# A change to a kernel

A Trainium2 kernel in raw Bass. Each change is traced through the code before it is run; then its result is given, and at the end why.

## The inputs

From the reference program:

~~~python
D_MODEL = 1024
BATCH = 1
SEQ = 256
DEPTH = 4
N_MIXERS = 3
N_LAYERS_A = (DEPTH + 2) // 3
N_LAYERS_B = (DEPTH + 1) // 3
N_LAYERS_C = DEPTH // 3
A_HEADS = 8
A_DK = 128
A_DV = 128
A_QK_W = A_HEADS * A_DK
A_V_W = A_HEADS * A_DV
A_CONV = 4
A_CHUNK = 64
A_IN_W = 2 * A_QK_W + 2 * A_V_W + 2 * A_HEADS
B_DH = 64
B_HEADS = D_MODEL // (2 * B_DH)
B_BLOCK = 128
REL_BUCKETS = 32
REL_MAX_DIST = 128
C_CHUNK = 128
C_HALF = 2 * D_MODEL
C_GROUPS = 8
C_GW = C_HALF // C_GROUPS
N_EXPERTS = 16
N_GROUPS = 4
EXPERTS_PER_GROUP = N_EXPERTS // N_GROUPS
TOP_K = 2
D_EXPERT = 512
DN_ALPHA = (2 * DEPTH) ** 0.25
DN_BETA = (8 * DEPTH) ** -0.25
EPS = 1e-5
kernel_name = "hybrid_deltanet_diffattn_gmlp_groupmoe"
_drawn_inputs = setup_inputs
def setup_inputs(seed: int = 0) -> dict:
    key = jax.random.key(seed)
    ks = iter(jax.random.split(key, 40))
    f32 = jnp.float32
    def nrm(shape, scale):
        return jax.random.normal(next(ks), shape, f32) * scale
    def gain(shape):
        return 1.0 + nrm(shape, 0.02)
    nA, nB, nC = N_LAYERS_A, N_LAYERS_B, N_LAYERS_C
    a_decay = jax.random.uniform(next(ks), (nA, A_HEADS), f32, 1.0, 16.0)
    dt = jnp.exp(jax.random.uniform(next(ks), (nA, A_HEADS), f32, math.log(1e-3), math.log(1e-1)))
    return {
        "x": nrm((BATCH, SEQ, D_MODEL), 1.0),
        "ln_mix_g": gain((DEPTH, D_MODEL)),
        "ln_mix_b": nrm((DEPTH, D_MODEL), 0.02),
        "ln_ffn_g": gain((DEPTH, D_MODEL)),
        "ln_ffn_b": nrm((DEPTH, D_MODEL), 0.02),
        "a_w_in": nrm((nA, D_MODEL, A_IN_W), D_MODEL ** -0.5),
        "a_conv": nrm((nA, A_CONV, 2 * A_QK_W + A_V_W), A_CONV ** -0.5),
        "a_a_log": jnp.log(a_decay),
        "a_dt_bias": dt + jnp.log(-jnp.expm1(-dt)),
        "a_norm_g": gain((nA, A_DV)),
        "a_w_out": nrm((nA, A_V_W, D_MODEL), A_V_W ** -0.5 * DN_BETA),
        "b_w_in": nrm((nB, D_MODEL, 3 * D_MODEL), D_MODEL ** -0.5),
        "b_lambda": nrm((nB, 4, B_DH), 0.1),
        "b_norm_g": gain((nB, 2 * B_DH)),
        "b_w_out": nrm((nB, D_MODEL, D_MODEL), D_MODEL ** -0.5 * DN_BETA),
        "rel_bias": nrm((REL_BUCKETS, B_HEADS), 0.2),
        "c_w_in": nrm((nC, D_MODEL, 2 * C_HALF), D_MODEL ** -0.5),
        "c_ln_g": gain((nC, C_HALF)),
        "c_ln_b": nrm((nC, C_HALF), 0.02),
        "c_w_s": nrm((nC, C_GROUPS, C_CHUNK, C_CHUNK), C_CHUNK ** -0.5),
        "c_b_s": gain((nC, C_GROUPS, C_CHUNK)),
        "c_w_out": nrm((nC, C_HALF, D_MODEL), C_HALF ** -0.5 * DN_BETA),
        "w_router": nrm((D_MODEL, N_EXPERTS), D_MODEL ** -0.5),
        "router_bias": nrm((N_EXPERTS,), 0.01),
        "e_w1": nrm((DEPTH, N_EXPERTS, D_MODEL, D_EXPERT), D_MODEL ** -0.5),
        "e_w3": nrm((DEPTH, N_EXPERTS, D_MODEL, D_EXPERT), D_MODEL ** -0.5),
        "e_w2": nrm((DEPTH, N_EXPERTS, D_EXPERT, D_MODEL), D_EXPERT ** -0.5 * DN_BETA),
    }
def setup_inputs(seed=0):
    import zlib
    import numpy as np
    out = dict(_drawn_inputs(seed))
    spreads = {}
    factors = {'a_norm_g': 2.977, 'b_norm_g': 3.091, 'c_ln_g': 21.365, 'c_ln_b': 46.419, 'c_b_s': 14.085}
    for name, (base, spread) in spreads.items():
        noise = np.random.default_rng([zlib.crc32(name.encode()), seed]).standard_normal(out[name].shape)
        drawn = base * np.exp(spread * noise) if base else spread * noise
        out[name] = __import__('jax').numpy.asarray(drawn.astype(out[name].dtype))
    for name, factor in factors.items():
        out[name] = (out[name] * factor).astype(out[name].dtype)
    return out
~~~

## The kernel

This version passes the check below. Parts that the changes do not touch are left out, as marked.

~~~python
import math
from contextlib import ExitStack
import concourse.bass as bass
from concourse import mybir
F32 = mybir.dt.float32
ACT = mybir.ActivationFunctionType
ALU = mybir.AluOpType
AX = mybir.AxisListType.X
P = 128
D = 1024
SEQ = 256
TT = SEQ // P
KC = D // P
# ... lines 14 to 16 left out
E = 16
GROUPS = 4
# ... lines 19 to 22 left out
EPS = 1e-5
L2EPS = 1e-6
BIG = 1e30
# ... lines 26 to 33 stand in the diff
TOEP = 384
C_ID, C_NEG, C_LV, C_IDC, C_CUM, C_BLK, C_TRI, C_CD = 0, 128, 192, 576, 640, 768, 896, 1024
C_IOTA = C_CD + 2 * E
# ... lines 37 to 43 stand in the diff
ALL_KINDS = tuple(i % 3 for i in range(DEPTH))
class Turns:
    def __init__(self):
        self.count = [0] * 8
        self.at = {}
    def take(self, bank, *key):
        self.at[key] = (bank, self.count[bank])
# ... lines 51 to 57 stand in the diff
        units.append((src, last))
    def heads_out(i, w_out):
        for tt in range(TT):
            for g in range(2):
                turns.take(2 + g, "oT", i, tt, g)
        for nh in range(2):
# ... lines 64 to 70 left out
    for i, kind in enumerate(kinds):
# ... lines 72 to 155 left out
        if with_moe:
            turns.take(2, "rtq", i)
            turns.take(0, "rt", i)
# ... lines 159 to 164 stand in the diff
            for k in range(KC):
                turns.take(k, "ht", 2 * i + 2, k)
    return turns.at, units
def trunk(nc, w, out, kinds=ALL_KINDS, with_moe=True):
    at, units = plan(kinds, with_moe, w)
    n_layers = len(kinds)
    with ExitStack() as ctx:
        def sb(name, shape):
            return ctx.enter_context(nc.sbuf_tensor(name, shape, F32))
        def sem(name):
            return ctx.enter_context(nc.semaphore(name))
        ring = [sb(f"ring{s}", [P, 8, 512]) for s in range(SLOTS)]
        H = sb("H", [P, TT, D])
        HT = sb("HT", [P, KC, SEQ])
        gB = sb("gB", [P, D])
        bB = sb("bB", [P, D])
        K_ = sb("consts_sb", [P, C_SB])
        ident = K_[:, C_ID:C_ID + P]
        neg_mask = K_[:, C_NEG:C_NEG + CHUNK]
        ident_chunk = K_[:, C_IDC:C_IDC + CHUNK]
        cum = K_[:, C_CUM:C_CUM + P]
        blk = K_[:, C_BLK:C_BLK + P]
# ... lines 187 to 192 stand in the diff
        mixrows = work[0:2 * DEPTH, 17408:18432]
        lncols = sb("lncols", [P, P])
        convrows = gB[0:96, P:3 * P].rearrange("p (a b) -> p a b", a=2)
# ... lines 196 to 212 left out
        mv = sb("mv", [P, TT, 2])
        rs = sb("rs", [P, 4, TT])
        placed = sb("placed", [P, TT, 2, PASSES * (E + 2)])
# ... lines 216 to 221 stand in the diff
        ssq = sb("ssq", [P, 4, TT, HEADS])
        lm = sb("lm", [P, 8])
        sm = sb("sm", [P, HEADS, 8])
        def view(lo, a, b):
            return work[:, lo:lo + a * b].rearrange("p (a b) -> p a b", a=a)
# ... lines 227 to 231 left out
        EGB, S = view(15360, HEADS, P), view(16384, HEADS, P)
# ... lines 233 to 251 left out
        def chunked(ps):
            return ps.rearrange("p (a b) -> p a b", b=CHUNK)
        bq, bk = view(0, HEADS, SEQ), view(2048, HEADS, SEQ)
        TB = work[:, 8192:8192 + HEADS * TOEP].rearrange("p (h k) -> p h k", h=HEADS)
        TBr = work[:, 15360:18432]
        flip = work[:, 11264:11392]
        L = [work[:, 11264 + 768 * n:11264 + 768 * n + 768].rearrange("p (m k) -> p m k", m=2) for n in range(2)]
        PA = [work[:, 12800 + 384 * n:12800 + 384 * n + 384] for n in range(2)]
        PT = [work[:, 13568 + 384 * n:13568 + 384 * n + 384] for n in range(2)]
        bO = view(14336, HEADS, SEQ)
        Vb = view(6144, TT, D)
        bOT = view(4096, HEADS, SEQ)
# ... lines 264 to 271 left out
        iota2 = K_[:, C_IOTA:C_IOTA + 2 * CAP]
        XH = view(0, TT, D)
        rt = view(8192, 8, TT * E)
        rg = view(8448, 8, TT * GROUPS)
        pairs = work[:, 8704:9216]
        sel, selgT = view(2048, TT, 2 * CAP), work[:, 2560:2816]
        x_ = view(2816, KC, 2 * CAP)
        sil = [work[:, 3840:4352], work[:, 6784:7296]]
        h_ = [work[:, 4352:4864], work[:, 7296:7808]]
        hT = [view(4864, 4, CAP), view(7808, 4, CAP)]
        y_ = work[:, 5120:6144]
# ... lines 283 to 288 stand in the diff
        slot_in = [sem(f"slot_in{s}") for s in range(SLOTS)]
        params_in = sem("params_in")
# ... lines 291 to 298 left out
        toep_in = sem("toep_in")
# ... lines 300 to 304 left out
        h_ready = sem("h_ready")
        mask_ready = sem("mask_ready")
        sel_ready = sem("sel_ready")
        spread_set = sem("spread_set")
# ... lines 309 to 314 stand in the diff
        silu_qkv = sem("silu_qkv")
        squares = sem("squares")
# ... lines 317 to 348 left out
        v_chain = sem("v_chain")
        a_chain = sem("a_chain")
        p_chain = sem("p_chain")
        class Chain:
            def __init__(self, eng, s):
                self.eng, self.s, self.n = eng, s, 0
            def then(self, ins):
                ins.then_inc(self.s, 1)
                self.n += 1
            def wait(self):
                self.eng.wait_ge(self.s, self.n)
            def link(self, ins):
                self.then(ins)
                self.wait()
        def wait_data(eng, *key):
            b, n = at[key]
            eng.wait_ge(filled[b], n + 1)
            return bank[b]
        def wait_copy(eng, *key):
            b, n = at[key]
            eng.wait_ge(drained[b], n + 1)
        def reads(j, tt, c, hg):
            return 6 * j + 2 * (2 * tt + c - 1) + hg + 1
        def emptied(ins, *key):
            ins.then_inc(drained[at[key][0]], 1)
# ... lines 374 to 377 left out
        def _(sp):
            def load(s, src):
                sp.dma_start(ring[s][:, :, :] if len(src.shape) == 3 and src.shape[1] == 8
                             else ring[s][:, :, :].rearrange("p a b -> p (a b)").rearrange("p (m n) -> p m n", m=4), src).then_inc(slot_in[s], 16)
# ... lines 382 to 385 left out
            def release(last):
                if last[0] == "moe":
                    _, i, p, q = last
                    if (p, q) == (E // 2 - 1, 5):
                        sp.wait_ge(filled[4], at[("moe", i)][4] + E // 2)
                    else:
                        sp.wait_ge(weights_read, (STEPS * (E // 2) - 1) * i + STEPS * p + FREED[q])
                else:
                    b, n = at[last]
                    sp.wait_ge(filled[b], n + 1)
            def expert_of(i, p, q):
                j, part = ((0, 0), (0, 1), (1, 0), (1, 1), (0, 2), (1, 2))[q]
                return expert_src(i, p * 2 + j, part)
            for tt in range(TT):
                sp.dma_start(H[:, tt, :], w["x"][0, tt * P:(tt + 1) * P, :]).then_inc(x_ready[tt], 16)
# ... lines 401 to 547 left out
        def _(act):
# ... lines 549 to 601 left out
            def delta(i, j, nn):
# ... lines 603 to 619 left out
                def tap(c):
# ... lines 621 to 625 left out
                    else:
                        dst = vT[:, c - 16, :]
# ... lines 628 to 711 left out
                def scale_state(tt, c):
                    before = (0, 0) if c else (0, 1)
                    for hg in range(2):
                        act.wait_ge(state_read, reads(j, tt, c, hg))
                        wait_copy(act, "su", i, *before, hg)
# ... lines 717 to 724 left out
            def attention(i, j):
# ... lines 726 to 731 left out
                def v_in(tt, nh):
                    emptied(a(Vb[:, tt, nh * 512:(nh + 1) * 512], wait_data(act, "v", i, tt, nh)[:, :], ACT.Copy), "v", i, tt, nh)
                for h in range(HEADS + 2):
# ... lines 735 to 747 left out
                    if h >= 2:
                        g = h - 2
                        emptied(a(bO[:, g, :], wait_data(act, "ob", i, g)[:, 0:SEQ], ACT.Copy), "ob", i, g)
            def gmlp(i, j):
# ... lines 752 to 756 left out
                for u in (4, 5, 6, 7, 0, 1, 2, 3):
                    for tt in range(TT):
                        ps = wait_data(act, "z", i, u, tt)
                        dst = v_[:, tt, (u - 4) * 512:(u - 3) * 512] if u >= 4 else u_[:, tt, u * 512:(u + 1) * 512]
# ... lines 761 to 766 left out
            def toeplitz():
                act.wait_ge(rel_out, 16)
                act.dma_start(flip, w["consts"][:, C_FLIP:C_ALL]).then_inc(toep_in, 16)
                for lo, n, off in ((0, P, P), (P, SEQ, 0)):
                    act.dma_start(TBr.rearrange("p (h k) -> p h k", h=HEADS)[:, :, lo:lo + n],
                                  bass.AP(tensor=scratch.tensor, offset=off, ap=[[1, P], [TOEP, HEADS], [1, n]])).then_inc(toep_in, 16)
            def experts(i):
                ahead(ACT.Exp)
                emptied(a(logitT, wait_data(act, "rtq", i)[:, 0:SEQ], ACT.Copy), "rtq", i)
# ... lines 776 to 782 stand in the diff
                        act.wait_ge(filled[b], it * 3 + (first[b] + 1))
                        a(sil[j][CAP:, :], bank[b][0:CAP, :], ACT.Silu).then_inc(silu_h, 1)
                        with act.If(counted[j] > CAP):
# ... lines 786 to 811 stand in the diff
            nn = 0
            for i, kind in enumerate(kinds):
                j = kinds[:i].count(kind)
# ... lines 815 to 836 left out
        def _(dve):
# ... lines 838 to 849 left out
            def block_stats(X, tt, b):
                own.then(v.bn_stats(stats[:, tt, 6 * b:6 * b + 6], X[:, tt, b * 512:(b + 1) * 512]))
            def aggregate(ts, blocks):
                nonlocal rsq
                own.wait()
# ... lines 855 to 870 left out
            def normalise(phase, tt):
                for kh in range(2):
                    dst = src = H[:, tt, kh * 512:(kh + 1) * 512]
                    if phase % 2:
                        dst = XH[:, tt, kh * 512:(kh + 1) * 512].rearrange("t (k p) -> t k p", p=P)
                        src = H[:, tt, :].rearrange("t (p k) -> t k p", k=KC)[:, 4 * kh:4 * kh + 4, :]
                    v.tensor_scalar(dst, src, mv[:, tt, 0:1], rs[:, 3, tt:tt + 1], ALU.subtract, ALU.mult).then_inc(xhat_ready, 1)
            def layer_norm(phase):
                rstd(2)
                if phase == last_phase:
                    dve.wait_ge(rows_in, 32 * len(phases))
                    for tt in range(TT):
                        own.then(v.scalar_tensor_tensor(H[:, tt, :], H[:, tt, :], mv[:, tt, 0:1], gB[:, :], ALU.subtract, ALU.mult))
                        own.wait()
                        v.scalar_tensor_tensor(H[:, tt, :], H[:, tt, :], rs[:, 3, tt:tt + 1], bB[:, :], ALU.mult, ALU.add).then_inc(h_ready, 1)
# ... lines 886 to 918 left out
            def delta(i, j, nn):
# ... lines 920 to 931 left out
                def conv(c):
                    ps = wait_data(dve, "conv", i, c)
                    dve.wait_ge(tap_ready, 24 * j + c + 1)
                    dst = cv[c % 4] if c < 16 else vT[:, c - 16, :]
# ... lines 936 to 942 left out
                def normed(n):
                    dve.wait_ge(rnorm, 8 * j + n + 1)
                    dst = (qT if n < 4 else kT)[:, 2 * (n % 4):2 * (n % 4) + 2, :]
# ... lines 946 to 1059 left out
                    emptied(v.tensor_copy(work[:, 8192 + n * 512:8192 + (n + 1) * 512], ps[:, :]), "flip", i, n)
# ... lines 1061 to 1089 left out
            def gmlp(i, j):
# ... lines 1091 to 1100 left out
                for tt in range(TT):
                    own.link(v.scalar_tensor_tensor(v_[:, tt, :], v_[:, tt, :], mv[:, tt, 0:1], gC, ALU.subtract, ALU.mult))
                    v.scalar_tensor_tensor(v_[:, tt, :], v_[:, tt, :], rs[:, 3, tt:tt + 1], bC, ALU.mult, ALU.add).then_inc(v_ln, 1)
# ... lines 1104 to 1114 left out
            def route(i):
                wait_copy(dve, "rt", i)
                R = [rt[:, n, :] for n in range(8)]
                V3 = lambda n: rt[:, n, :].rearrange("p (t e) -> p t e", t=TT)
# ... lines 1119 to 1121 left out
                def ranks(x, sets, outp):
# ... lines 1123 to 1130 left out
                    own.wait()
# ... lines 1132 to 1138 left out
                v.scalar_tensor_tensor(G4(7), G4(3), 2.0, rg[:, 2, :].unsqueeze(2).to_broadcast([P, TT * GROUPS, 4]), ALU.is_lt, ALU.mult).then_inc(mask_ready, 1)
# ... lines 1140 to 1150 left out
            def experts(i, nres):
                route(i)
                rank(i)
                first = at[("moe", i)]
                def columns(first_col, cap):
                    return lncols[:, first_col:first_col + KC].unsqueeze(2).to_broadcast([P, KC, cap])
                g_col, b_col = KC * i, 32 + KC * i
                iota = iota2[:, 0:CAP]
                def by_m(h):
                    return h[CAP:, :].rearrange("c (m p) -> c p m", m=4)
                def part(b):
                    tt, nh = (b - 4) // 2, (b - 4) % 2
                    return H[:, tt, nh * 512:(nh + 1) * 512]
                def pair_x(g):
                    sl = x_[:, 4 * g:4 * g + 4, :]
                    v.tensor_tensor(sl, bank[g][:, :].rearrange("p (k c) -> p k c", k=4),
                                    lncols[:, g_col + 4 * g:g_col + 4 * g + 4].unsqueeze(2).to_broadcast([P, 4, 2 * CAP]), ALU.mult).then_inc(x_scaled, 1)
                def pair_x_shift(g):
                    sl = x_[:, 4 * g:4 * g + 4, :]
                    v.tensor_tensor(sl, sl, lncols[:, b_col + 4 * g:b_col + 4 * g + 4].unsqueeze(2).to_broadcast([P, 4, 2 * CAP]),
                                    ALU.add).then_inc(drained[g], 1)
                for tt in range(TT):
                    for j in range(2):
                        ins = v.tensor_scalar(sel[:, tt, CAP * j:CAP * (j + 1)], iota, place[:, tt, j:j + 1], None, ALU.is_equal)
                ins.then_inc(sel_ready, 1)
# ... lines 1176 to 1181 stand in the diff
                        out = spread[Q * a:Q * (a + 1), :, :].rearrange("p q (n t b) -> p t q n b", t=TT, b=4)
                        ins = v.tensor_copy(out[:, :, :, :, tb], placed[Q * tb:Q * (tb + 1), :, :, a // 2:E:2])
                ins.then_inc(spread_set, 1)
                for g in range(2):
                    wait_data(dve, "first", i, g)
# ... lines 1187 to 1192 stand in the diff
                    own.then(v.tensor_tensor(H[:, tt, :].rearrange("t (p k) -> t k p", k=KC), XH[:, tt, :].rearrange("t (k p) -> t k p", k=KC),
                                             gB[:, :].rearrange("t (p k) -> t k p", k=KC), ALU.mult))
# ... lines 1195 to 1271 stand in the diff
            ps = wait_data(dve, "cols")
            v.tensor_copy(lncols[:, 64:], ps[:, 64:P])
            v.tensor_copy(lncols[:, 0:64].rearrange("p (r k) -> p k r", k=KC), ps[:, 400:464].rearrange("p (k r) -> p k r", k=KC))
# ... lines 1275 to 1279 left out
            nres = 1
            for i, kind in enumerate(kinds):
# ... lines 1282 to 1286 left out
                elif kind == 1:
# ... lines 1288 to 1291 left out
                    for tt in range(TT):
# ... lines 1293 to 1295 left out
                        own.wait()
# ... lines 1297 to 1303 left out
                dve.wait_ge(h_ready, 2 * nres)
# ... lines 1305 to 1315 left out
        def _(pe):
            mm, tr = nc.tensor.matmul, nc.tensor.transpose
            unit_n = 0
            def fill(*key):
                b, n = at[key]
                if n:
                    pe.wait_ge(drained[b], n)
                return bank[b]
            def done(ins, *key):
                ins.then_inc(filled[at[key][0]], 1)
# ... lines 1326 to 1332 left out
            def ht_chunks(phase):
                src = XH if phase % 2 else H
# ... lines 1335 to 1618 left out
            def experts(i):
# ... lines 1620 to 1632 left out
                pe.wait_ge(mask_ready, i + 1)
                mask = [rt[:, 7, tt * E:(tt + 1) * E] for tt in range(TT)]
# ... lines 1635 to 1645 stand in the diff
                    return head, ins
                def up(b, x, w1, w3, later=None, then=None):
                    for k in range(KC):
                        if later is not None and k == then[0]:
                            later(*then[1:])
                        for lo, wt in ((0, w1), (CAP, w3)):
                            ins = mm(bank[b][lo:lo + CAP, :], x[:, k, :], wt[:, k, :], start=k == 0, stop=k == KC - 1, skip_group_check=True)
                            head = ins if k + lo == 0 else head
                    return head, ins
                def turn(b, columns, h):
                    for n, tile in enumerate(columns):
                        tr(bank[b][:, n * P:(n + 1) * P], tile, ident)
                    for m in range(4):
                        c = SEQ + m * CAP
                        ins = tr(bank[b][:, c:c + CAP], h[CAP:, m * P:(m + 1) * P], ident[CAP:, CAP:])
                        head = ins if m == 0 else head
                    return head, ins
                def down(b, h, w2):
                    for m in range(4):
                        for nh in range(2):
                            ins = mm(bank[b][nh * CAP:(nh + 1) * CAP, :], h[:, m, :], w2[:, m, nh * 512:(nh + 1) * 512],
                                     start=m == 0, stop=m == 3, skip_group_check=True)
# ... lines 1668 to 1695 stand in the diff
                            with pe.Fori(1, PASSES) as n:
                                with pe.If(counted[j] > n * CAP):
# ... lines 1698 to 1730 stand in the diff
                        free(2 + j, 2)
                        head, tail = down(2 + j, hT[j], w2)
# ... lines 1733 to 1755 stand in the diff
            pe.wait_ge(ident_in, 16)
            ht_chunks(0)
# ... lines 1758 to 1788 left out
def constants():
# ... lines 1790 to 1810 left out
    mine, other = np.arange(4)[:, None], np.arange(4)[None, :]
    c[:, C_CD:C_CD + E] = (other < mine).reshape(1, E)
# ... lines 1813 to 1818 stand in the diff
        "a_w_out", "b_w_in", "b_lambda", "b_norm_g", "b_w_out", "rel_bias", "c_w_in", "c_ln_g", "c_ln_b", "c_w_s",
        "c_b_s", "c_w_out", "w_router", "router_bias", "e_w1", "e_w3", "e_w2"]
# ... lines 1821 to 1833 left out
~~~

## The check

Each version is built for the chip and then run in the instruction-level simulator with its race detector on. The run must end, and the outputs must be finite and agree with the reference within bounds. A version can fail by a data race, a semaphore race, a deadlock, NaN or inf, wrong values, a read of memory that it has not written, or a refusal by the build. The simulator fills memory that was never written with NaN and refuses most reads of bytes that still belong to an earlier tile.

## Change 1, to the kernel above

~~~diff
--- before.py
+++ after.py
@@ -26,8 +26,11 @@
 LEVELS = 6
 CAP = 64
 PASSES = SEQ // CAP
-PASS_STEPS = 13
-PAIR_TURNS = (1, 1, 3, 3, 1, 1, 1, 1)
+PASS_STEPS = 10
+GATHER_STEPS = 3
+PAIR_TURNS = (0, 0, 3, 3, 1, 1, 1, 1)
+CG_BANKS = (4, 5, 6, 7, 0, 1, 4, 5)
+XC = 2 * SEQ + CAP
 FREED = (1, 1, 2, 2, 3, 4)
 STEPS = 4
 REL_BUCKETS = 32
@@ -37,7 +40,8 @@
 C_FOLD = C_IOTA + 2 * CAP
 C_SLOT = C_FOLD + E
 Q = 32
-C_SB = C_SLOT + Q
+C_CHUNK = C_SLOT + Q
+C_SB = C_CHUNK + 2 * SEQ // CAP
 C_OH = C_SB
 C_FLIP = C_OH + TOEP
 C_ALL = C_FLIP + P
@@ -51,7 +55,7 @@
         self.count[bank] += 1
     def loop(self, key, per_pass, passes):
         self.at[key] = list(self.count)
-        self.count = [c + n * passes - (b < 2) for b, (c, n) in enumerate(zip(self.count, per_pass))]
+        self.count = [c + n * passes for c, n in zip(self.count, per_pass)]
 def plan(kinds, with_moe, w):
     turns, units = Turns(), []
     def unit(src, last):
@@ -159,6 +163,8 @@
             turns.take(1, "rank", i)
             for n in range(2):
                 turns.take(n, "first", i, n)
+            for k in range(KC):
+                turns.take(CG_BANKS[k], "cg", i, k)
             turns.loop(("moe", i), PAIR_TURNS, E // 2)
             units.append(("moe", i))
         if i < len(kinds) - 1:
@@ -187,6 +193,7 @@
         tri = K_[:, C_TRI:C_TRI + P]
         slot_no = K_[:, C_SLOT:C_SLOT + Q]
         fold = K_[:, C_FOLD:C_FOLD + E]
+        chunk_base = K_[:, C_CHUNK:C_SB]
         onehot = bB[0:REL_BUCKETS + 1, 0:TOEP]
         work = sb("work", [P, 18432])
         lnrows = gB[2 * 32:, 0:P]
@@ -216,6 +223,8 @@
         place, gates = placed[:, :, 0, :], placed[:, :, 1, 0:E]
         spread = sb("spread", [P, 2, E // 2 * TT * P // Q])
         counts = ctx.enter_context(nc.sbuf_tensor("counts", [1, E], mybir.dt.int32))
+        starts = ctx.enter_context(nc.sbuf_tensor("starts", [1, E + 2], mybir.dt.int32))
+        before = sb("before", [P, 2, 8 + E])
         abr = sb("abr", [P, 8, TT, HEADS])
         gsc = sb("gsc", [P, 8, TT, HEADS])
         egl = sb("egl", [P, TT, HEADS, 2])
@@ -283,6 +292,7 @@
         m_sel, m_x = view(6144, TT, CAP), view(6272, KC, CAP)
         m_sil, m_turned, m_y = [work[:, 8704 + 512 * n:9216 + 512 * n] for n in range(3)]
         m_selg, m_h = view(10240, TT, 2 * CAP), work[:, 10496:11008]
+        xc, sel_all, slots = view(11008, KC, XC), view(15616, TT, 2 * SEQ), work[:, 16640:17152]
         bank = [ctx.enter_context(nc.psum_tensor(f"bank{b}", [P, 512], F32)) for b in range(8)]
         filled = [sem(f"filled{b}") for b in range(8)]
         drained = [sem(f"drained{b}") for b in range(8)]
@@ -309,6 +319,7 @@
         selb_step = sem("selb_step")
         silu_h = sem("silu_h")
         x_scaled = sem("x_scaled")
+        x_moved = sem("x_moved")
         baton = sem("baton")
         weights_read = sem("weights_read")
         tap_ready = sem("tap_ready")
@@ -776,7 +787,8 @@
                 emptied(a(rt[:, 0, :], wait_data(act, "rt", i)[:, 0:TT * E], ACT.Exp, scale=-1.0), "rt", i)
                 wait_copy(act, "rank", i)
                 first = at[("moe", i)]
-                def pair(it):
+                def pair(it, lead):
+                    more = GATHER_STEPS if lead else 0
                     counted = [act.value_load(counts[0:1, bass.ds(it * 2 + j, 1)], min_val=0, max_val=SEQ) for j in range(2)]
                     for j in range(2):
                         b = 2 + j
@@ -786,26 +798,31 @@
                             with act.Fori(1, PASSES) as n:
                                 with act.If(counted[j] > n * CAP):
                                     b0 = act.snap(steps_done)
-                                    act.wait_ge(baton, b0 + 5)
+                                    act.wait_ge(baton, b0 + (more + 2))
                                     a(m_sil[CAP:, :], bank[5][0:CAP, :], ACT.Silu).then_inc(baton, 1)
-                                    act.wait_ge(baton, b0 + 8)
+                                    act.wait_ge(baton, b0 + (more + 5))
                                     a(m_turned, bank[6][:, :], ACT.Copy).then_inc(baton, 1)
-                                    act.wait_ge(baton, b0 + 10)
+                                    act.wait_ge(baton, b0 + (more + 7))
                                     a(m_y, bank[7][:, :], ACT.Copy).then_inc(baton, 1)
-                                    act.reg_add(steps_done, steps_done, PASS_STEPS)
+                                    act.reg_add(steps_done, steps_done, PASS_STEPS + more)
                     for j in range(2):
                         b = 2 + j
                         act.wait_ge(filled[b], it * 3 + (first[b] + 2))
                         a(hT[j], bank[b][:, SEQ:].rearrange("p (m c) -> p m c", m=4), ACT.Copy).then_inc(drained[b], 1)
+                        if lead and j == 0:
+                            for k in range(1, KC, 2):
+                                ps = wait_data(act, "cg", i, k)
+                                c = KC * i + k
+                                emptied(a(xc[:, k, 0:2 * SEQ], ps[:, :], ACT.Identity, scale=lncols[:, c:c + 1], bias=lncols[:, c + 32:c + 33]), "cg", i, k)
                     for j in range(2):
                         b = 2 + j
                         act.wait_ge(filled[b], it * 3 + (first[b] + 3))
                         for nh in range(2):
                             ins = a(y_[CAP * j:CAP * (j + 1), nh * 512:(nh + 1) * 512], bank[b][nh * CAP:(nh + 1) * CAP, :], ACT.Copy)
                         ins.then_inc(drained[b], 1)
-                with act.Fori(0, E // 2 - 1) as it:
-                    pair(it)
-                pair(E // 2 - 1)
+                pair(0, True)
+                with act.Fori(1, E // 2) as it:
+                    pair(it, False)
             steps_done = act.alloc_register("steps_done_act")
             act.reg_mov(steps_done, 1)
             wait_copy(act, "cols")
@@ -1176,6 +1193,7 @@
                 ps = wait_data(dve, "rank", i)
                 for n in range(1, PASSES):
                     own.then(v.tensor_scalar(place[:, :, n * (E + 2):n * (E + 2) + E], place[:, :, 0:E], -1.0 * CAP * n, None, ALU.add))
+                own.then(v.tensor_copy(before[:, 0, 9:8 + E], ps[:, 2 * E:3 * E - 1]))
                 emptied(v.tensor_copy(counts[0:1, :], ps[0:1, 2 * E:3 * E]), "rank", i)
                 for a in range(4):
                     for tb in range(4):
@@ -1187,6 +1205,28 @@
                     pair_x(g)
                     dve.wait_ge(x_scaled, E * i + g + 1)
                     pair_x_shift(g)
+                own.wait()
+                for n in range(4):
+                    src, dst = before[:, n % 2, :], before[:, 1 - n % 2, :]
+                    own.link(v.tensor_tensor(dst[:, 8:], src[:, 8:], src[:, 8 - (1 << n):8 + E - (1 << n)], ALU.add))
+                offset = before[:, 0, 8:]
+                own.then(v.tensor_copy(starts[0:1, 0:E], offset[0:1, :]))
+                own.then(v.tensor_tensor(slots.rearrange("p (a b) -> p a b", b=CAP), iota.unsqueeze(1).to_broadcast([P, 2 * SEQ // CAP, CAP]),
+                                         chunk_base.unsqueeze(2).to_broadcast([P, 2 * SEQ // CAP, CAP]), ALU.add))
+                own.then(v.memset(xc[:, :, 2 * SEQ:], 0.0))
+                V3 = lambda n: rt[:, n, :].rearrange("p (t e) -> p t e", t=TT)
+                own.link(v.scalar_tensor_tensor(V3(0), place[:, :, 0:E], 1.0, offset.unsqueeze(1).to_broadcast([P, TT, E]), ALU.add, ALU.add))
+                own.link(v.tensor_tensor(rt[:, 1, :], rt[:, 0, :], rt[:, 7, :], ALU.mult))
+                own.then(v.tensor_reduce(rg[:, 0, 0:TT], V3(1), AX, ALU.max))
+                own.link(v.tensor_reduce(rg[:, 1, 0:TT], V3(1), AX, ALU.add))
+                own.link(v.tensor_tensor(rg[:, 2, 0:TT], rg[:, 1, 0:TT], rg[:, 0, 0:TT], ALU.subtract))
+                for tt in range(TT):
+                    own.link(v.tensor_scalar(sel_all[:, tt, :], slots, rg[:, 0, tt:tt + 1], None, ALU.is_equal))
+                    ins = v.scalar_tensor_tensor(sel_all[:, tt, :], slots, rg[:, 2, tt:tt + 1], sel_all[:, tt, :], ALU.is_equal, ALU.add)
+                    if tt:
+                        ins.then_inc(sel_ready, 1)
+                    else:
+                        own.then(ins)
                 dve.wait_ge(spread_set, i + 1)
                 dve.wait_ge(rows_scaled, 2 * i + 1)
                 for tt in range(TT):
@@ -1195,77 +1235,88 @@
                 own.wait()
                 for tt in range(TT):
                     v.tensor_tensor(H[:, tt, :], H[:, tt, :], bB[:, :], ALU.add).then_inc(h_ready, 1)
-                def pair(it, final):
+                def scattered(s, final):
+                    for b in range(4, 8):
+                        dve.wait_ge(drained[b], s + first[b])
+                        dve.wait_ge(filled[b], s + (first[b] + 1))
+                        v.tensor_tensor(part(b), bank[b][:, :], part(b), ALU.add).then_inc(drained[b], 1)
+                        if final:
+                            dve.wait_ge(drained[b], first[b] + E // 2)
+                            block_stats(H, (b - 4) // 2, (b - 4) % 2)
+                def pair(it, lead):
+                    more = GATHER_STEPS if lead else 0
+                    counted = [dve.value_load(counts[0:1, bass.ds(it * 2 + j, 1)], min_val=0, max_val=SEQ) for j in range(2)]
+                    def over_sel(it, j, n):
+                        b0 = dve.snap(steps_done)
+                        dve.wait_ge(baton, b0)
+                        for tt in range(TT):
+                            at_n = place[:, tt, bass.ds(n * (E + 2) + (it * 2 + j), 1)]
+                            ins = v.tensor_scalar(m_selg[:, tt, :], iota2, at_n, gates[:, tt, bass.ds(it * 2 + j, 1)], ALU.is_equal, ALU.mult)
+                            if lead:
+                                ins = v.tensor_scalar(m_sel[:, tt, :], iota, at_n, None, ALU.is_equal)
+                        if not lead:
+                            start = dve.value_load(starts[0:1, bass.ds(it * 2 + j, 1)], min_val=0, max_val=2 * SEQ - CAP)
+                            ins = v.tensor_copy(m_x, xc[:, :, bass.ds(nc.s_assert_le(start + n * CAP, 2 * SEQ), CAP)])
+                        ins.then_inc(baton, 1)
+                    def move_x(j):
+                        start = dve.value_load(starts[0:1, bass.ds(it * 2 + (2 + j), 1)], min_val=0, max_val=2 * SEQ)
+                        v.tensor_copy(x_[:, :, CAP * j:CAP * (j + 1)], xc[:, :, bass.ds(start, CAP)]).then_inc(x_moved, 1)
+                    for j in range(2):
+                        b = 2 + j
+                        with dve.If(counted[j] > CAP):
+                            over_sel(it, j, 1)
+                        dve.wait_ge(silu_h, it * 2 + (E * i + j + 1))
+                        v.tensor_tensor(by_m(h_[j]), bank[b][CAP:, :], sil[j][CAP:, :], ALU.mult).then_inc(drained[b], 1)
+                        if not lead:
+                            move_x(j)
+                        with dve.If(counted[j] > CAP):
+                            with dve.Fori(1, PASSES) as n:
+                                with dve.If(counted[j] > n * CAP):
+                                    with dve.If(n > 1):
+                                        over_sel(it, j, n)
+                                    b0 = dve.snap(steps_done)
+                                    if lead:
+                                        dve.wait_ge(baton, b0 + 2)
+                                        v.tensor_tensor(m_x, bank[4][:, :].rearrange("p (k c) -> p k c", k=KC), columns(g_col, CAP), ALU.mult).then_inc(baton, 1)
+                                        dve.wait_ge(baton, b0 + 3)
+                                        v.tensor_tensor(m_x, m_x, columns(b_col, CAP), ALU.add).then_inc(baton, 1)
+                                    dve.wait_ge(baton, b0 + (more + 3))
+                                    v.tensor_tensor(by_m(m_h), bank[5][CAP:, :], m_sil[CAP:, :], ALU.mult).then_inc(baton, 1)
+                                    dve.wait_ge(h_ready, 2 * nres)
+                                    dve.wait_ge(baton, b0 + (more + 9))
+                                    for b in range(4, 8):
+                                        ins = v.tensor_tensor(part(b), bank[b][:, :], part(b), ALU.add)
+                                    ins.then_inc(baton, 1)
+                                    dve.reg_add(steps_done, steps_done, PASS_STEPS + more)
+                    if lead:
+                        for k in range(0, KC, 2):
+                            ps = wait_data(dve, "cg", i, k)
+                            emptied(v.tensor_scalar(xc[:, k, 0:2 * SEQ], ps[:, :], lncols[:, g_col + k:g_col + k + 1],
+                                                    lncols[:, b_col + k:b_col + k + 1], ALU.mult, ALU.add), "cg", i, k)
+                        for k in range(KC):
+                            wait_copy(dve, "cg", i, k)
+                        for j in range(2):
+                            move_x(j)
+                    steps = dve.snap(steps_done)
+                    dve.wait_ge(baton, steps)
+                    if not lead:
+                        scattered(it - 1, False)
                     blocks = TT * P // Q
                     at_b = [spread[:, q, bass.ds(it * blocks, blocks)].unsqueeze(2).to_broadcast([P, blocks, Q]) for q in range(2)]
                     b3 = selb.rearrange("p (n c) -> p n c", c=Q)
                     v.tensor_tensor(b3, slot_no.unsqueeze(1).to_broadcast([P, blocks, Q]), at_b[0], ALU.is_equal).then_inc(selb_step, 1)
                     dve.wait_ge(selb_step, it * 2 + (E * i + 1))
                     v.tensor_tensor(b3, b3, at_b[1], ALU.mult).then_inc(selb_step, 1)
-                    if not final:
-                        for tt in range(TT):
-                            for j in range(2):
-                                v.tensor_scalar(sel[:, tt, CAP * j:CAP * (j + 1)], iota, place[:, tt, bass.ds(it * 2 + (j + 2), 1)], None, ALU.is_equal)
                     dve.wait_ge(selb_step, it * 2 + (E * i + 2))
                     v.transpose(selgT, selb).then_inc(sel_ready, 1)
-                    counted = [dve.value_load(counts[0:1, bass.ds(it * 2 + j, 1)], min_val=0, max_val=SEQ) for j in range(2)]
-                    def over_sel(it, j, n):
-                        b0 = dve.snap(steps_done)
-                        dve.wait_ge(baton, b0)
-                        for tt in range(TT):
-                            at_n = place[:, tt, bass.ds(n * (E + 2) + (it * 2 + j), 1)]
-                            v.tensor_scalar(m_selg[:, tt, :], iota2, at_n, gates[:, tt, bass.ds(it * 2 + j, 1)], ALU.is_equal, ALU.mult)
-                            ins = v.tensor_scalar(m_sel[:, tt, :], iota, at_n, None, ALU.is_equal)
-                        ins.then_inc(baton, 1)
-                    for j in range(2):
-                        b = 2 + j
-                        with dve.If(counted[j] > CAP):
-                            over_sel(it, j, 1)
-                        dve.wait_ge(silu_h, it * 2 + (E * i + j + 1))
-                        v.tensor_tensor(by_m(h_[j]), bank[b][CAP:, :], sil[j][CAP:, :], ALU.mult).then_inc(drained[b], 1)
-                        with dve.If(counted[j] > CAP):
-                            with dve.Fori(1, PASSES) as n:
-                                with dve.If(counted[j] > n * CAP):
-                                    with dve.If(n > 1):
-                                        over_sel(it, j, n)
-                                    b0 = dve.snap(steps_done)
-                                    dve.wait_ge(baton, b0 + 2)
-                                    v.tensor_tensor(m_x, bank[4][:, :].rearrange("p (k c) -> p k c", k=KC), columns(g_col, CAP), ALU.mult).then_inc(baton, 1)
-                                    dve.wait_ge(baton, b0 + 3)
-                                    v.tensor_tensor(m_x, m_x, columns(b_col, CAP), ALU.add).then_inc(baton, 1)
-                                    dve.wait_ge(baton, b0 + 6)
-                                    v.tensor_tensor(by_m(m_h), bank[5][CAP:, :], m_sil[CAP:, :], ALU.mult).then_inc(baton, 1)
-                                    dve.wait_ge(h_ready, 2 * nres)
-                                    dve.wait_ge(baton, b0 + 12)
-                                    for b in range(4, 8):
-                                        ins = v.tensor_tensor(part(b), bank[b][:, :], part(b), ALU.add)
-                                    ins.then_inc(baton, 1)
-                                    dve.reg_add(steps_done, steps_done, PASS_STEPS)
-                    if not final:
-                        dve.wait_ge(filled[0], it + (first[0] + 1))
-                        pair_x(0)
-                        dve.wait_ge(x_scaled, it * 2 + (E * i + 3))
-                        pair_x_shift(0)
-                    dve.wait_ge(h_ready, 2 * nres)
-                    if not final:
-                        dve.wait_ge(filled[1], it + (first[1] + 1))
-                        pair_x(1)
-                        dve.wait_ge(x_scaled, it * 2 + (E * i + 4))
-                        pair_x_shift(1)
-                    steps = dve.snap(steps_done)
-                    dve.wait_ge(baton, steps)
-                    for b in range(4, 8):
-                        dve.wait_ge(drained[b], it + first[b])
-                        dve.wait_ge(filled[b], it + (first[b] + 1))
-                        v.tensor_tensor(part(b), bank[b][:, :], part(b), ALU.add).then_inc(drained[b], 1)
-                        if final:
-                            dve.wait_ge(drained[b], first[b] + E // 2)
-                            block_stats(H, (b - 4) // 2, (b - 4) % 2)
-                with dve.Fori(0, E // 2 - 1) as it:
+                pair(0, True)
+                with dve.Fori(1, E // 2) as it:
                     pair(it, False)
-                pair(E // 2 - 1, True)
+                scattered(E // 2 - 1, True)
             steps_done = dve.alloc_register("steps_done_dve")
             dve.reg_mov(steps_done, 1)
+            own.then(v.memset(before[:, :, :], 0.0))
+            own.then(v.memset(starts[:, :], 0))
             v.memset(place[:, :, :], -1.0).then_inc(baton, 1)
             dve.wait_ge(baton, 1)
             ht_chunks(0)
@@ -1635,11 +1686,9 @@
                 mm(ps[:, 0:2 * E], tri, rt[:, 7, :], start=True, stop=False, skip_group_check=True)
                 mm(ps[:, E:3 * E], ones[:, :], mask[0].unsqueeze(1).to_broadcast([P, 2, E]), start=False, stop=False, skip_group_check=True)
                 done(mm(ps[:, 2 * E:3 * E], ones[:, :], mask[1], start=False, stop=True, skip_group_check=True), "rank", i)
-                def gather(g, later=None):
+                def gather(g):
                     for k in range(4):
                         for tt in range(TT):
-                            if later is not None and (k, tt) == (3, TT - 1):
-                                later(3, 1)
                             ins = mm(bank[g][:, k * 2 * CAP:(k + 1) * 2 * CAP], XH[:, tt, (4 * g + k) * P:(4 * g + k + 1) * P], sel[:, tt, :],
                                      start=tt == 0, stop=tt == TT - 1)
                             head = ins if k + tt == 0 else head
@@ -1668,28 +1717,67 @@
                             head = ins if m + nh == 0 else head
                     return head, ins
                 first = at[("moe", i)]
-                pe.wait_ge(sel_ready, (E // 2 + 1) * i + 1)
+                ready = (E // 2 + 2) * i
+                pe.wait_ge(sel_ready, ready + 1)
                 for g in range(2):
                     fill("first", i, g)
                     done(gather(g)[1], "first", i, g)
                 wait_copy(pe, "rank", i)
                 slot = [(unit_n + q) % SLOTS for q in range(6)]
                 loads = [(unit_n + q) // SLOTS - (slot[q] == 0) for q in range(6)]
-                def pair(it, final):
+                def scatter(s, last_wait=None):
+                    steps = pe.snap(steps_done)
+                    pe.wait_ge(baton, steps)
+                    pe.wait_ge(sel_ready, s + (ready + 3))
+                    for b in (2, 3):
+                        pe.wait_ge(drained[b], s * 3 + (first[b] + 3))
+                    for tt in range(TT):
+                        for nh in range(2):
+                            b = 4 + 2 * tt + nh
+                            pe.wait_ge(drained[b], s + first[b])
+                            if b == 7 and last_wait is not None:
+                                last_wait(3, 1)
+                            mm(bank[b][:, :], selgT[:, tt * P:(tt + 1) * P], y_[:, nh * 512:(nh + 1) * 512], start=True, stop=True).then_inc(filled[b], 1)
+                def compact():
+                    steps = pe.snap(steps_done)
+                    pe.wait_ge(baton, steps)
+                    pe.wait_ge(sel_ready, ready + 2)
+                    for k in range(KC):
+                        ps = fill("cg", i, k)
+                        for tt in range(TT):
+                            ins = mm(ps[:, :], XH[:, tt, k * P:(k + 1) * P], sel_all[:, tt, :], start=tt == 0, stop=tt == TT - 1)
+                        done(ins, "cg", i, k)
+                def pair(it, lead):
+                    more = GATHER_STEPS if lead else 0
                     counted = [pe.value_load(counts[0:1, bass.ds(it * 2 + j, 1)], min_val=0, max_val=SEQ) for j in range(2)]
                     def free(b, n):
                         pe.wait_ge(drained[b], it * PAIR_TURNS[b] + (first[b] + n))
+                    def pass_free(b):
+                        if lead:
+                            pe.wait_ge(drained[b], at[("cg", i, b - 4)][1])
+                        else:
+                            pe.wait_ge(drained[b], it + (first[b] - 1))
+                    def second_half():
+                        wait_copy(pe, "first", i, 1)
                     def weights(q):
                         pe.wait_ge(slot_in[slot[q]], it * 16 + 16 * (loads[q] + 1))
                         return ring[slot[q]]
                     def by_rows(q):
                         return weights(q)[:, :, :].rearrange("p a b -> p (a b)").rearrange("p (m n) -> p m n", m=4)
-                    free(0, 0)
+                    if lead:
+                        wait_copy(pe, "first", i, 0)
                     for j in range(2):
                         w1, w3 = weights(2 * j), weights(2 * j + 1)
                         free(2 + j, 0)
-                        head, tail = up(2 + j, x_[:, :, CAP * j:CAP * (j + 1)], w1, w3, free, (KC - 1, 2, 1) if j else (KC // 2, 1, 0))
+                        if not lead:
+                            pe.wait_ge(x_moved, it * 2 + (E * i + j - 1))
                         if j:
+                            head, tail = up(2 + j, x_[:, :, CAP:], w1, w3, free, (KC - 1, 2, 1))
+                        elif lead:
+                            head, tail = up(2 + j, x_[:, :, 0:CAP], w1, w3, second_half, (KC // 2,))
+                        else:
+                            head, tail = up(2 + j, x_[:, :, 0:CAP], w1, w3)
+                        if j or not lead:
                             head.then_inc(weights_read, 1)
                         tail.then_inc(filled[2 + j], 1)
                         with pe.If(counted[j] > CAP):
@@ -1698,33 +1786,34 @@
                                     b0 = pe.snap(steps_done)
                                     w2 = by_rows(4 + j)
                                     for b in range(4, 8):
-                                        free(b, 0)
+                                        pass_free(b)
                                     pe.wait_ge(baton, b0 + 1)
-                                    for k in range(KC):
-                                        for tt in range(TT):
-                                            ins = mm(bank[4][:, k * CAP:(k + 1) * CAP], XH[:, tt, k * P:(k + 1) * P], m_sel[:, tt, :], start=tt == 0, stop=tt == TT - 1)
-                                    ins.then_inc(baton, 1)
-                                    pe.wait_ge(baton, b0 + 4)
+                                    if lead:
+                                        for k in range(KC):
+                                            for tt in range(TT):
+                                                ins = mm(bank[4][:, k * CAP:(k + 1) * CAP], XH[:, tt, k * P:(k + 1) * P], m_sel[:, tt, :], start=tt == 0, stop=tt == TT - 1)
+                                        ins.then_inc(baton, 1)
+                                        pe.wait_ge(baton, b0 + 4)
                                     up(5, m_x, w1, w3)[1].then_inc(baton, 1)
-                                    pe.wait_ge(baton, b0 + 7)
+                                    pe.wait_ge(baton, b0 + (more + 4))
                                     turn(6, [m_selg[:, tt, :] for tt in range(TT)], m_h)[1].then_inc(baton, 1)
-                                    pe.wait_ge(baton, b0 + 9)
+                                    pe.wait_ge(baton, b0 + (more + 6))
                                     down(7, m_turned[:, SEQ:].rearrange("p (m c) -> p m c", m=4), w2)[1].then_inc(baton, 1)
-                                    pe.wait_ge(baton, b0 + 11)
+                                    pe.wait_ge(baton, b0 + (more + 8))
                                     for tt in range(TT):
                                         for nh in range(2):
                                             rr = slice(nh * CAP, (nh + 1) * CAP)
                                             ins = mm(bank[4 + 2 * tt + nh][:, :], m_turned[rr, tt * P:(tt + 1) * P], m_y[rr, :], start=True, stop=True)
                                     ins.then_inc(baton, 1)
-                                    pe.reg_add(steps_done, steps_done, PASS_STEPS)
+                                    pe.reg_add(steps_done, steps_done, PASS_STEPS + more)
                     head, tail = turn(2, [], h_[0])
                     head.then_inc(weights_read, 1)
                     tail.then_inc(filled[2], 1)
-                    if not final:
-                        pe.wait_ge(sel_ready, it + ((E // 2 + 1) * i + 2))
-                        gather(0, free)[1].then_inc(filled[0], 1)
+                    if lead:
+                        compact()
+                        free(3, 1)
                     else:
-                        free(3, 1)
+                        scatter(it - 1, free)
                     turn(3, [], h_[1])[1].then_inc(filled[3], 1)
                     for j in range(2):
                         w2 = by_rows(4 + j)
@@ -1733,23 +1822,10 @@
                         if j:
                             head.then_inc(weights_read, 1)
                         tail.then_inc(filled[2 + j], 1)
-                    if not final:
-                        head, tail = gather(1)
-                        head.then_inc(weights_read, 1)
-                        tail.then_inc(filled[1], 1)
-                    steps = pe.snap(steps_done)
-                    pe.wait_ge(baton, steps)
-                    pe.wait_ge(sel_ready, it + ((E // 2 + 1) * i + 2))
-                    free(2, 3)
-                    free(3, 3)
-                    for tt in range(TT):
-                        for nh in range(2):
-                            b = 4 + 2 * tt + nh
-                            free(b, 0)
-                            mm(bank[b][:, :], selgT[:, tt * P:(tt + 1) * P], y_[:, nh * 512:(nh + 1) * 512], start=True, stop=True).then_inc(filled[b], 1)
-                with pe.Fori(0, E // 2 - 1) as it:
+                pair(0, True)
+                with pe.Fori(1, E // 2) as it:
                     pair(it, False)
-                pair(E // 2 - 1, True)
+                scatter(E // 2 - 1)
                 unit_n += 3 * E
             steps_done = pe.alloc_register("steps_done_pe")
             pe.reg_mov(steps_done, 1)
@@ -1813,6 +1889,7 @@
     c[:, C_CD + E:C_CD + 2 * E] = (other > mine).reshape(1, E)
     c[:, C_SLOT:C_SLOT + Q] = m // Q * Q % CAP + np.arange(Q)[None, :]
     c[:, C_IOTA:C_IOTA + 2 * CAP] = np.arange(2 * CAP) % CAP
+    c[:, C_CHUNK:C_SB] = CAP * np.arange(2 * SEQ // CAP)[None, :] + 1
     c[:, C_FOLD:C_FOLD + E] = m % (2 * E) == np.arange(E)[None, :]
     return c
 _INS = ["x", "ln_mix_g", "ln_mix_b", "ln_ffn_g", "ln_ffn_b", "a_w_in", "a_conv", "a_a_log", "a_dt_bias", "a_norm_g",
~~~

### Trace

1. The hunks in order.
   - Constants: `PASS_STEPS` 13 to 10, `GATHER_STEPS=3`, `PAIR_TURNS` banks 0 and 1 to 0, `CG_BANKS`, `XC=576`, and `C_CHUNK` (8 new columns).
   - Plan: `loop` loses `-(b < 2)`; eight `cg` turns are taken.
   - Memory: `chunk_base`, `starts`, `before`, `xc`, `sel_all`, `slots`; semaphore `x_moved`.
   - ACT: baton offsets, odd `cg` evacuations, lead pair peeled first.
   - DVE: expert offsets, `sel_all`, `move_x`, `scattered`.
   - PE: `compact`, `scatter` delayed by one pair, `weights_read` moved.
   - Host constants for the chunk bases.

2. Space. `C_IOTA=1056`, `C_FOLD=1184`, `C_SLOT=1200`, `C_CHUNK=1232`, `C_SB=1240`. Growth is 32 B of constants, 72 B of `starts` and 192 B of `before`, below 400 B. The total has left-out tensors and cannot be formed. Inside `work`, `xc` spans 11008 to 15616, `sel_all` to 16640 and `slots` 16640 to 17152. The older MoE views end at 11008 (`m_h`), and `mixrows` starts at 17408. These pieces are disjoint.

3. Do the offsets come out right? `before[:,0,8]` is 0 and 9..23 receive counts 0..14 from `ps[:, 2*E:3*E-1]`. Four shifts of 1, 2, 4 and 8 read down to index 0, all memset zeros. The last step (n=3) lands in buffer 0, so `offset` is the exclusive prefix. Each step is `own.link`, so the same-engine read after write that the Trainium skill's VectorE page warns of is waited for. On the next layer `[8]` is again 0, since it summed zeros.

4. Is `sel_all` a correct permutation? `slots` holds 1..512. `place+1+offset`, times the selected mask, gives two nonzero slots per token. Max and sum minus max give both. With 256 tokens and TOP_K 2, every one of 512 columns is named once. Columns 512..575 of `xc` are memset to 0. A window that runs into the next expert reads finite data whose gate selection is zero. Nothing here is read unwritten.

5. Baton, ordinary pass: DVE 1, PE up 2, ACT (waits 2) 3, DVE (waits 3) 4, PE turn (4) 5, ACT (5) 6, PE down (6) 7, ACT (7) 8, PE (8) 9, DVE (9) 10. `PASS_STEPS=10` matches. Lead pass: 1, gather 2, scale 3, shift 4, up 5, ACT (waits 5) 6, DVE (6) 7, PE (7) 8, ACT (8) 9, PE (9) 10, ACT (10) 11, PE (11) 12, DVE (12) 13. All three engines add 13.

6. `weights_read`. The old code gave 4 per pair and 3 in the last, 31 a layer. New: the lead gives up(3), turn(2), down(3), which is 3; each later pair adds the head of up(2), so 3+7*4=31. `FREED` value 4 of pair p is now met by the head of up(2) in pair p+1. Could that need the very slot it frees? `it * 16` in `weights` means each pair reuses six slots, so q=5's slot is not needed by q=0 or q=1 of the next pair. Unit (7,5) waits `filled[4]` at `first[4]+8`, which `scatter(7)` supplies.

7. Bank turns. `cg` uses banks 4,5,6,7,0,1,4,5. Bank 4 therefore gains two turns before `first[4]`, and DVE drains k=0 and k=6. Bank 5's k=1 and k=7 are drained by ACT. Does `compact` deadlock at k=6, waiting for k=0? DVE reaches k=0 after both `h_` multiplies, whose `silu_h` depends on ups already issued. ACT reaches k=1 after `filled[2]` from turn(2), issued before `compact`. Both make progress.

8. `pass_free`: in the lead it waits for the count before each bank's first `cg` turn. At it=1 it needs `first[b]`, all `cg` drains; at it=2 `first+1`, scatter 0 drained; at it=7 `first+6`, scatter 5. Scatter it-1 is issued after the passes of pair it. No bank is overwritten while being read.

9. `sel_ready`: per layer 1 (sel), 1 (`sel_all`) and 8 transposes, 10 = `E//2+2`. Scatter s waits `ready+s+3`, so s=0 needs 3, s=3 needs 6, s=7 needs 10. The transpose of pair it overwrites `selgT` only after `scattered(it-1)` waits on all four `filled` counts. `y_` is rewritten by ACT after down, which PE issues behind scatter it-1; the skill's TensorE page states matmuls complete in order.

10. `x_moved`: 16 per layer. PE at it=1 waits `E*i+1` and `E*i+2`; at it=7, 13 and 14. The write into `x_` follows `silu_h`, so the up that read it is finished, and passes read `m_x`. At it=7 the indices are 16 and 17 of 18, zeroed at the start, so the dead move reads columns 0..63. `over_sel` runs only for counts above n*64, so start+n*64 stays below 512 and the read below 576.

11. The removed `dve.wait_ge(h_ready, 2 * nres)`: does `scattered` read H before `H + bB` lands? The two adds precede the lead's `cg` evacuations on DVE. DVE then waits on drained counts that its own later k=0..6 instructions raise, and on `selb_step`. VectorE is strict FIFO by the skill, so those increments follow the H writes. In a pass the `h_ready` wait remains. Consecutive scatters wait `drained[b] >= s+first[b]`. Closed by those waits.

12. `starts` and `counts` loads by DVE: `starts` is followed by several `own.link`, `counts` by the kept `spread_set` wait. ACT's Identity takes `lncols` columns c and c+32, matching DVE's `g_col`, `b_col`. GpSimd touches none of the PSUM reads.

13. The widened part of `work`. `toeplitz` fills `flip` (11264..11392) and `TBr` (15360..18432) by DMA behind `rel_out` only. If it runs before layer 0's experts, `xc` and `sel_all` would overwrite it. Its call site is left out. If it follows the experts on ACT, the final dead `move_x` reads 11008+576k for 64 columns: 11008..11072, 11584..11648, up to 15040..15104. These miss both targets, and earlier moves are ordered through `x_moved`, PE and `filled`. The printed lines show no fault.

14. Weighing: the counters, banks and slots agree on the first, middle and last trips. The riskiest printed access is `scattered` on H, closed by the `cg` and `selb_step` waits. The remaining doubt is the unseen user of 11008..17152. The forecast is a pass.

Verdict before the run: it passes the check (chance of passing: 77 in 100).

### Result

The version failed with a data race.

~~~text
RaceCondition: Single-core race (core 0)
WRITE(work) without proper synchronization with prior op WRITE(work) that updates toep_in to 32, but this WRITE only waited on toep_in >= 0. The prior op is SDMA packets on HWDGE queue of Activation (qActDynamicHW) engines 0,1,2,3,4,5,6,7,8,9,10,11,12,13,14,15 (#25 on engine 0).
Prior Instruction I-1057 : ACT DMACopy out=[dt.float32@work_set+15360:[[18432, 128], [384, 8], [1, 128]]] in=[dt.float32@toeplitz_rows_set+128:[[1, 128], [384, 8], [1, 128]]] queue=qActDynamicHW mode=Copy oob_is_err=True cce_op=AluOpType.bypass single_packet=False ant_dge_precooked=True  update:S[toep_in]+=16
Current Instruction I-3231 : DVE TensorTensor out=[dt.float32@work_set+16640:[[18432, 128], [1, 512]]] in=[dt.float32@consts_sb_set+1056:[[1240, 128], [0, 8], [1, 64]], dt.float32@consts_sb_set+1232:[[1240, 128], [1, 8], [0, 64]]] op=AluOpType.add  update:S[v_chain]++1
~~~

## Trying a fix

The message sets a DVE write of `slots` (work 16640, 512 columns, semaphore `v_chain`) against the earlier ACT DMA into `TBr` (work from 15360, 128 columns in each of 8 rows of 384, `toep_in` to 32). DVE waited for `toep_in` 0. The call of `toeplitz()` is left out, but likely stands before layer 0's experts, the case step 13 left open. The new line `xc, sel_all, slots = ...` occupies 11008 to 17152, so it covers `flip` and most of `TBr`. A DVE wait would only order the overwrite and lose the tables before attention. About 4224 columns outside those targets cannot hold `xc`'s 4608. The repair must issue all three DMAs after the preceding experts' last DVE use, but before attention; ACT's experts tail provides that place.

~~~diff
--- before.py
+++ after.py
@@ -777,4 +777,7 @@
                     emptied(a(uT[:, 2 * g:2 * g + 2, :], ps[:, :].rearrange("p (a b) -> p a b", a=2), ACT.Copy), "uT", i, g)
             def toeplitz():
+                if not with_moe or kinds[0] == 1:
+                    load_toeplitz()
+            def load_toeplitz():
                 act.wait_ge(rel_out, 16)
                 act.dma_start(flip, w["consts"][:, C_FLIP:C_ALL]).then_inc(toep_in, 16)
@@ -824,4 +827,7 @@
                 with act.Fori(1, E // 2) as it:
                     pair(it, False)
+                if 1 in kinds[i + 1:i + 2]:
+                    act.wait_ge(drained[7], first[7] + E // 2)
+                    load_toeplitz()
             steps_done = act.alloc_register("steps_done_act")
             act.reg_mov(steps_done, 1)
~~~

`drained[7]` reaches `first[7] + E // 2` only in `scattered(7)`, after every DVE use of the three views; DVE's earlier `cg` waits cover ACT's writes and PE's reads. `scattered(7)` needs nothing more from ACT, so the wait ends. `toep_in` still totals 48 and no space is added. The risk is a left-out reader that expects the tables before the experts finish, or another overlap that this race hid. A pass is likely. Chance of passing: 80 in 100.

The patched version deadlocked.

~~~text
DeadlockException: Deadlock detected!
simulate(): machine quiescent with 18 timeline(s) still parked — deadlock:
  core 0 I-13304: parked on SemWait { wait: SyncWait { sync_type: semaphore, id: 150, ant_name: Some("weights_read"), wait_mode: sem_ge_reg, wait_value: None, wait_reg: Some("SP_tmp_158") }, receive_overhead_ns: 0 }
  core 0 I-1478: parked on SemWait { wait: SyncWait { sync_type: semaphore, id: 102, ant_name: Some("filled2"), wait_mode: sem_ge_imm, wait_value: Some(66), wait_reg: None }, receive_overhead_ns: 8 }
  core 0 I-1480: parked on DeviceAcquire { device: Engine { engine: Activation, component: WAIT_STAGE }, role: OTHER, parts: DeviceParts { mask: 65535, mode: 0 } }
  core 0 I-4291: parked on SemWait { wait: SyncWait { sync_type: semaphore, id: 147, ant_name: Some("x_scaled"), wait_mode: sem_ge_imm, wait_value: Some(17), wait_reg: None }, receive_overhead_ns: 7 }
[cut]
~~~

### A second try, on top of the first

The run shows the first try's fault gone: no race is reported, and another fault that it hid now shows. In the printed part of the message, which is cut, `x_scaled` is awaited at 17. The only remaining wait is `dve.wait_ge(x_scaled, E * i + g + 1)`, which gives 17 at `i=1`, `g=0`. Before the change each pair but the last also called `pair_x(0)` and `pair_x(1)`, making 2 + 7*2 = 16 increments per layer. The change removed those calls, so a layer now adds 2 and the count stands at 3 here. DVE stops, and the waits for `filled2` and `weights_read` likely follow from that. The wait has to count 2 per layer. `silu_h`, `selb_step` and `x_moved` still rise by 16 and need no change.

~~~diff
--- before.py
+++ after.py
@@ -1210,5 +1210,5 @@
                     wait_data(dve, "first", i, g)
                     pair_x(g)
-                    dve.wait_ge(x_scaled, E * i + g + 1)
+                    dve.wait_ge(x_scaled, 2 * i + g + 1)
                     pair_x_shift(g)
                 own.wait()
~~~

With base `2 * i`, the waits of successive layers are 1, 2, then 3, 4, up to 8, each met by the `pair_x` just issued on DVE, so the shift still follows its multiply. The other printed per-layer totals agree: `sel_ready` 10, `weights_read` 31, `x_moved` 16. No space is added. The risk is a race or wrong value in the rest of layer 1 and in layers 2 and 3, which the deadlock kept from running. A pass is the likelier outcome. Chance of passing: 83 in 100.

The patched version passed the check.

The run confirms that both patches together pass; the patched version was not run on a chip. It cures both faults and gives up the overlap of the bias-table load with the preceding experts. That the call stood before layer 0's experts was a guess at left-out lines. "The repair must issue all three DMAs after" is too strong: moving the views to bytes that `flip` and `TBr` do not use would also separate the writes.

## Why change 1 failed

Two writes of the same bytes need an order, and data that a later reader needs must not be overwritten in between. `toeplitz` itself waits only on `rel_out`; its call site is left out. Before the change the expert views ended at 11008, so disjoint bytes protected `flip` and `TBr`, not a semaphore.

A chip is harmed as well (not run). Either writer may land last, and even with the DMA first the bias rows are overwritten before the later attention.

The second fault has its own rule: a wait's count must be one that the increments before it can reach. While `pair_x` ran in the loop, `E * i` matched the increments of the earlier layers; with only the two calls before the loop left, the base is `2 * i`.

The trace in hindsight. Step 13 is where the forecast went wrong. It named the overlap of `toeplitz` with `xc` and `sel_all`, then set it aside and examined only the reads by `move_x` for the case of a later call. Its closing claim that the printed lines show no fault was false: the printed `x_scaled` wait is one. Step 2's "These pieces are disjoint" compared the new views with the expert views and `mixrows`, not with `flip` or `TBr`.

The printed layout showed the danger. `TBr` and `flip` lay wholly above the old end of the expert views, and the printed load has no wait on the experts. The other branch of step 13 needed an order for the `slots` write against `toep_in`, and the printed DVE lines before it have none.

No step visited `dve.wait_ge(x_scaled, E * i + g + 1)`. Step 10 counted `x_moved` but not `x_scaled`. Counting layer 1 would have shown a certain hang from printed code, so a pass was excluded regardless of the call site, and the second run showed that hang once the race was gone. Step 14's claim that the counters agree was therefore false for `x_scaled`.

To carry over. When new views grow into a shared work buffer, compare them with every view of it that is filled for a later reader. Where they overlap and the new views are used before that reader, a wait between the two writes is not enough: the fill must also come after the last use of the new views ahead of the reader, and nothing may overwrite it before its reader. When a loop loses calls that increment a semaphore, recount every remaining wait on it for the second layer.
